# A change to a kernel

A Trainium2 kernel in Tile. Each change is traced through the code before it is run; then its result is given, and at the end why.

## The inputs

From the reference program:

~~~python
D_MODEL = 1024
BATCH = 1
SEQ = 1024
DEPTH = 1
CHUNK = 64
D_MIX = D_MODEL
GDN_HEADS = 4
GDN_HEAD_DIM = 128
GDN_WIDTH = GDN_HEADS * GDN_HEAD_DIM
SC_WIDTH = D_MIX - GDN_WIDTH
SC_GROUPS = 8
GDN_CONV = 4
SC_CONV = 3
D_FF = -(-8 * D_MODEL // (3 * 256)) * 256
RMS_EPS = 1e-6
L2_EPS = 1e-6
Q_OFF = 0
K_OFF = GDN_WIDTH
V_OFF = 2 * GDN_WIDTH
Z_OFF = 3 * GDN_WIDTH
A_OFF = 4 * GDN_WIDTH
BETA_OFF = A_OFF + GDN_HEADS
SCB_OFF = BETA_OFF + GDN_HEADS
SCC_OFF = SCB_OFF + SC_WIDTH
SCH_OFF = SCC_OFF + SC_WIDTH
D_IN = SCH_OFF + SC_WIDTH
kernel_name = "hybrid_gdn_shortconv_adaln_block"
_drawn_inputs = setup_inputs
def setup_inputs(seed: int = 0) -> dict:
    key = jax.random.key(seed)
    ks = jax.random.split(key, 20)
    f32 = jnp.float32
    nrm = lambda k, shape, scale: jax.random.normal(k, shape, f32) * scale
    dt = jnp.exp(jax.random.uniform(ks[8], (DEPTH, GDN_HEADS), f32, math.log(1e-3), math.log(1e-1)))
    return {
        "x": nrm(ks[0], (BATCH, SEQ, D_MODEL), 1.0),
        "c": nrm(ks[1], (BATCH, D_MODEL), 1.0),
        "w_ada": nrm(ks[2], (DEPTH, D_MODEL, 6 * D_MODEL), 0.5 * D_MODEL ** -0.5),
        "b_ada": nrm(ks[3], (DEPTH, 6 * D_MODEL), 0.02),
        "norm1_w": 1.0 + nrm(ks[4], (DEPTH, D_MODEL), 0.02),
        "w_in": nrm(ks[5], (DEPTH, D_MODEL, D_IN), D_MODEL ** -0.5),
        "conv_qkv_w": nrm(ks[6], (DEPTH, GDN_CONV, 3 * GDN_WIDTH), GDN_CONV ** -0.5),
        "A_log": jnp.log(jax.random.uniform(ks[7], (DEPTH, GDN_HEADS), f32, 1.0, 16.0)),
        "dt_bias": dt + jnp.log(-jnp.expm1(-dt)),
        "gdn_norm_w": 1.0 + nrm(ks[9], (DEPTH, GDN_HEAD_DIM), 0.02),
        "conv_short_w": nrm(ks[10], (DEPTH, SC_CONV, SC_WIDTH), SC_CONV ** -0.5),
        "w_out": nrm(ks[11], (DEPTH, D_MIX, D_MODEL), D_MIX ** -0.5),
        "norm2_w": 1.0 + nrm(ks[12], (DEPTH, D_MODEL), 0.02),
        "w_gate": nrm(ks[13], (DEPTH, D_MODEL, D_FF), D_MODEL ** -0.5),
        "w_up": nrm(ks[14], (DEPTH, D_MODEL, D_FF), D_MODEL ** -0.5),
        "w_down": nrm(ks[15], (DEPTH, D_FF, D_MODEL), D_FF ** -0.5),
        "norm_f_w": 1.0 + nrm(ks[16], (D_MODEL,), 0.02),
    }
def setup_inputs(seed=0):
    import zlib
    import numpy as np
    out = dict(_drawn_inputs(seed))
    spreads = {}
    factors = {'norm1_w': 5.691, 'gdn_norm_w': 64.0, 'norm2_w': 53.549, 'norm_f_w': 8.744}
    for name, (base, spread) in spreads.items():
        noise = np.random.default_rng([zlib.crc32(name.encode()), seed]).standard_normal(out[name].shape)
        drawn = base * np.exp(spread * noise) if base else spread * noise
        out[name] = __import__('jax').numpy.asarray(drawn.astype(out[name].dtype))
    for name, factor in factors.items():
        out[name] = (out[name] * factor).astype(out[name].dtype)
    return out
~~~

## The kernel

This version passes the check below. Parts that the changes do not touch are left out, as marked.

~~~python
import threading
from contextlib import ExitStack
import concourse.bass as bass
import concourse.tile as tile
from concourse import mybir
from concourse.masks import make_identity
from concourse._compat import with_exitstack
F32 = mybir.dt.float32
F32R = mybir.dt.float32r
BF16 = mybir.dt.bfloat16
AF = mybir.ActivationFunctionType
ALU = mybir.AluOpType
# ... lines 13 to 17 left out
D = 1024
KB = 8
# ... lines 20 to 66 left out
):
# ... lines 68 to 84 left out
    PE, DVE, ACT, POOL, SP = (Ordered(n, e) for n, e in (
        ("pe", nc.tensor), ("dve", nc.vector), ("act", nc.scalar), ("pool", nc.gpsimd), ("sp", nc.sync)))
# ... lines 87 to 98 left out
    cst = ctx.enter_context(tc.tile_pool(name="cst", bufs=1))
    hp_ = ctx.enter_context(tc.tile_pool(name="hp", bufs=1))
    wst = ctx.enter_context(tc.tile_pool(name="wst", bufs=1))
    psp = ctx.enter_context(tc.tile_pool(name="psp", bufs=1, space=PSUM))
    drp = ctx.enter_context(tc.tile_pool(name="drp", bufs=1, space=DRAM))
# ... lines 104 to 121 left out
    x2t_scr = drp.tile([KB, P, HT], F32, name="x2t_scr", tag="x2t_scr")
# ... lines 123 to 127 left out
    ones_r = cst.tile([P, P], F32R, name="ones", tag="ones")
    ones = ones_r.bitcast(F32)
# ... lines 130 to 132 left out
    warm = cst.tile([P, 1], F32, name="warm", tag="warm")
# ... lines 134 to 157 left out
    def dma(out, in_):
        SP.dma_start(out=out, in_=in_)
# ... lines 160 to 169 left out
    def split(raw, hi, lo, eng, hi_eng=ACT):
        cpy(hi_eng, hi, raw)
        eng.tensor_tensor(lo, raw, hi.bitcast(F32), ALU.subtract)
# ... lines 173 to 212 left out
    def norm_rs(t, pool, tag, jt="junk", rs=None):
# ... lines 214 to 219 left out
        p1 = rsqrt_pow(rs, st[:, 1:2], 1)
# ... lines 221 to 223 left out
    for i, t in enumerate(x0):
        rs, sq, p0, p1 = norm_rs(t, sp, "n1")
# ... lines 226 to 236 left out
    accs = {m: psp.tile([P, HT], F32, name=nm("acc"), tag=f"b{i}") for i, m in enumerate(heads01)}
# ... lines 238 to 251 left out
    class Sim:
# ... lines 253 to 291 left out
        def region(self, ap):
# ... lines 293 to 302 left out
            lo = hi = f0
            for s, n in dims[1:]:
                if s < 0:
                    lo += s * (n - 1)
                else:
                    hi += s * (n - 1)
            return name, p0, p0 + dims[0][1], lo, hi + 1, ap.space == bass.MemoryType.DRAM
        def cost(self, eng, op, a, k):
            outs, ins = [], []
            pos = [v for v in a if hasattr(v, "tensor")]
            if "out" in k:
                outs.append(k["out"])
            else:
                outs.append(pos.pop(0))
            ins += pos
            for n, v in k.items():
                if n != "out" and hasattr(v, "tensor"):
                    (outs if n == "accum_out" else ins).append(v)
# ... lines 321 to 332 left out
            elif eng == "act":
                big = max([n] + [v.free_size() for v in ins])
                busy = 0.15 + (0.1 if hasattr(k.get("scale"), "tensor") else 0.0) + big * 0.0007 + (0.19 if "accum_out" in k else 0.0)
                lat = busy + 0.25
                func = [v for v in a if isinstance(v, type(AF.Silu)) and v in (AF.Silu, AF.Exp, AF.Ln)] if op == "activation" else []
                if func:
                    table = str(func[0]).split(".")[-1]
# ... lines 340 to 355 left out
        def ready(self, eng, outs, ins):
            t = 0.0
            for w, aps in ((True, outs), (False, ins)):
                for ap in aps:
                    name, p0, p1, f0, f1, dram = self.region(ap)
                    for a in self.acc.get(name, ()):
                        if (w or a[5]) and a[0] < p1 and p0 < a[1] and a[2] < f1 and f0 < a[3]:
                            if eng == "pe" and a[6] == "pe" or dram and w or eng == "dma" and w and a[5] and a[6] == "dma":
# ... lines 364 to 366 left out
        def record(self, eng, outs, ins, end, read_end):
            for w, aps in ((False, ins), (True, outs)):
                for ap in aps:
                    name, p0, p1, f0, f1, dram = self.region(ap)
                    l = self.acc.setdefault(name, [])
                    if w and not dram:
                        l[:] = [a for a in l if not (p0 <= a[0] and a[1] <= p1 and f0 <= a[2] and a[3] <= f1)]
                    elif not w:
                        l[:] = [a for a in l if a[5] or not (a[6] == eng and p0 <= a[0] and a[1] <= p1 and f0 <= a[2] and a[3] <= f1)]
                    l.append([p0, p1, f0, f1, end if w else read_end, w, eng])
# ... lines 377 to 385 left out
        def start_of(self, way):
            eng, (outs, ins, busy, lat, table), at = way
            if at is None:
                at = way[2] = self.ready("dma" if lat is None else eng, outs, ins) + MARGIN.get(eng, 0.0)
            t = max(at, self.t[eng])
            return t + 1.28 if table and table != self.table else t
        def data_time(self, aps):
            t = 0.0
            for ap in aps:
                name, p0, p1, f0, f1, _ = self.region(ap)
                for a in self.acc.get(name, ()):
                    if a[5] and a[0] < p1 and p0 < a[1] and a[2] < f1 and f0 < a[3]:
# ... lines 398 to 409 left out
        def settle(self):
            again = True
            while again:
# ... lines 413 to 421 left out
        def run(self):
            while True:
                self.settle()
                best, cand = None, []
                for task in self.tasks:
# ... lines 427 to 432 left out
                    cand.append((prio(task), t, task["n"], r[1][r[2]], task))
# ... lines 434 to 454 left out
                self.idle.setdefault(eng, []).append((self.t[eng], t, busy, task["name"], "", outs[0].tensor.name))
                self.t[eng] = t + busy
                self.now = max(self.now, t)
                self.record("dma" if lat is None else eng, outs, ins, end, rd)
# ... lines 459 to 471 left out
    g1c, b2c, s2c, g5c = (mod_c[:, 8 * i:8 * i + 8] for i in range(4))
# ... lines 473 to 479 left out
    for t, at in [(x0[0], 7.9), (x0[1], 9.4), (x0[2], 11.1), (x0[3], 12.3)] + [(cols_a, 5.0), (nb1, 9.7), (c_act, 4.0), (c_bc, 7.2)]:
        sim.acc[t.tensor.name] = [[0, P, 0, 1 << 30, at, True, None]]
# ... lines 482 to 497 left out
    def ecopy(dst, src):
        sim.either([("act", "copy", nc.scalar.copy, (dst, src), {}), ("dve", "tensor_copy", nc.vector.tensor_copy, (dst, src), {})])
    def escale(dst, src, col):
        sim.either([("act", "activation", nc.scalar.activation, (dst, src, AF.Copy), dict(scale=col)),
                    ("dve", "tensor_scalar", nc.vector.tensor_scalar, (dst, src, col, None, ALU.mult), {})])
    def esplit(src, hi, lo):
        ecopy(hi, src)
        DVE.tensor_tensor(lo, src, hi.bitcast(F32), ALU.subtract)
# ... lines 506 to 512 left out
    def load0():
        for k in range(KB):
            t = wa[k] = was.tile(wap, [P, 2, D], F32, "wa")
            for s_ in (1, 0):
                dma(t[:, s_], w_mod[k, :, s_])
            done.add(("wa", k))
            t = wrs.tile(sp, [P, 768], F32, "wr")
            dma(t, w_in0[k])
# ... lines 521 to 523 left out
    def sums0():
        cb = c_bc.rearrange("p a b c -> p (a b c)")
        for k in range(KB):
# ... lines 527 to 529 left out
            for s_, col in ((1, s1c), (0, b1c)):
                r = mods[:, 2 * k + s_:2 * k + s_ + 1]
                DVE.scalar_tensor_tensor(t[:, s_], t[:, s_], 1.0, cb, ALU.mult, ALU.mult, accum_out=r)
                if s_:
                    ACT.activation(s1c[:, k:k + 1], r, AF.Identity, bias=nb1[:, k:k + 1], scale=n1c[:, k:k + 1])
# ... lines 535 to 550 left out
    def h_make(k, h, ps, first=None):
        hf = hfs.tile(sp, [P, HT], F32, "hf")
        ACT.activation(h[:, 0, :], ps, AF.Identity, bias=b1c[:, k:k + 1], scale=s1c[:, k:k + 1])
        if first is not None:
            first[k] = h
        if first and k:
            ACT.activation(hf, ps, AF.Identity, bias=b1c[:, k:k + 1], scale=s1c[:, k:k + 1])
        else:
            sim.either([("act", "activation", nc.scalar.activation, (hf, ps, AF.Identity), dict(bias=b1c[:, k:k + 1], scale=s1c[:, k:k + 1])),
                        ("dve", "tensor_scalar", nc.vector.tensor_scalar, (hf, ps, s1c[:, k:k + 1], b1c[:, k:k + 1], ALU.mult, ALU.add), {})])
        free(ps)
        DVE.tensor_tensor(h[:, 1, :], hf, h[:, 0, :].bitcast(F32), ALU.subtract)
        free(hf)
    def wsplit0():
        for k in range(KB):
# ... lines 566 to 570 left out
            DVE.tensor_tensor(u[:, 1, :], wr[k], u[:, 0, :].bitcast(F32), ALU.subtract)
            free(wr[k])
            whl[k] = u
    def acc0():
        for _ in range(HEAT[2]):
            mm(heat[:, 0:P], ones, ident)
        for k in range(KB):
# ... lines 578 to 581 left out
            for wi, xi, m in ways:
# ... lines 583 to 588 left out
                if k == KB - 1 and xi == 1:
                    done.add(("acc", m))
            free(whl[k])
    def evac_qkv(ps, m, hf):
# ... lines 593 to 607 left out
        if a == 2:
            vT[hd, hf] = vts.tile(b1p, [P, HT], F32, "vT")
            ACT.activation(vT[hd, hf], cv, AF.Silu)
        else:
            ACT.activation(qkT[hd, hf][:, 1 - a, :], cv, AF.Silu)
        free(cv)
        done.add(("qkv"[a], hd, hf))
    def setup():
        sim.wait(lambda: "loads0" in done)
        dma(ct, consts)
        dma(hv[:, 0:4], A_log[0].partition_broadcast(P))
        dma(hv[:, 4:8], dt_bias[0].partition_broadcast(P))
        wabr = raw((P, KB, 8))
        dma(flat(wabr), w_ab)
        dma(c_scr, c_bc.rearrange("p a b c -> p (a b c)"))
# ... lines 623 to 625 left out
        DVE.tensor_tensor(wab[:, :, 8:16], wabr, wab[:, :, 0:8].bitcast(F32), ALU.subtract)
        free(wabr)
        done.add("wab")
    def first_evac(m):
        sim.wait(lambda: "cols_b" in done and "b1" in done and ("acc", m) in done)
        evac_qkv(accs[m], m, 0)
    def ab_phase(hf):
        sim.wait(lambda: "wab" in done and H[KB - 1][0] is not None and (hf == 0 or "h1" in done))
        ps = bank(chb, "ab")
# ... lines 635 to 645 left out
        lo = cst.tile([P, 4, 8], F32, name=nm("ablo"), tag="ablo", bufs=1)
        ab = cst.tile([P, 4, 8], F32, name=nm("ab"), tag="ab", bufs=1)
        DVE.tensor_copy(lo, ptv[:, :, 8:16])
        DVE.tensor_tensor(ab, ptv[:, :, 0:8], lo, ALU.add)
# ... lines 650 to 663 left out
        ACT.activation(eb, ab[:, :, 4:8], AF.Exp, scale=-1.0)
# ... lines 665 to 691 left out
        DVE.tensor_tensor(g_lo, flat(G), g_hi.bitcast(F32), ALU.subtract)
        dlt = sm("dlt")
        DVE.tensor_tensor(flat(dlt), pg[:, 16:32], flat(G), ALU.subtract)
# ... lines 695 to 700 left out
    def h1_load():
        sim.wait(lambda: "loads0" in done)
        for j in range(4):
            t = xp.tile([P, 2, HT], F32, name=nm("xt"), tag="x", bufs=8)
            dma(t, x_t[2 * j:2 * j + 2, :, HT:D].rearrange("k p c -> p k c"))
            x1t.append(t)
# ... lines 707 to 711 left out
        ps = bank(chb, "RS")
        mm(ps, ones, flat(dg))
# ... lines 714 to 718 left out
    def h1_work():
        sim.wait(lambda: "x1" in done)
        while h1_left:
            k = h1_left.pop(0)
# ... lines 723 to 726 left out
            DVE.scalar_tensor_tensor(h[:, 1, :], hf, b1c[:, k:k + 1], h[:, 0, :].bitcast(F32), ALU.add, ALU.subtract)
# ... lines 728 to 762 left out
    def ev_b(i):
        def ev(ps, hf):
# ... lines 765 to 768 left out
            dma(y_scr[4 + i, :, hf * HT:(hf + 1) * HT], cv)
# ... lines 770 to 772 left out
    def ev_z(h):
        def ev(ps, hf):
            zs = cvs.tile(b1p, [P, HT], F32, "zs")
            ACT.activation(zs, ps, AF.Silu)
            free(ps)
            dma(z_scr[h, :, hf * HT:(hf + 1) * HT], zs)
# ... lines 779 to 781 left out
    def tiles_of(kind, i, halves):
        if kind == "q":
            def start():
                sim.wait(lambda: "b1" in done)
                live[0] += 1
                qkT[i, halves[0]] = qks.tile(b1p, [P, 2, HT], F32, "qkT")
            return [((m0 + i) * P, halves, lambda ps, hf, m=m0 + i: evac_qkv(ps, m, hf), start if m0 == MT_K else None)
                    for m0 in (MT_K, MT_Q, MT_V)]
        if kind == "z":
            return [(Z_COL + i * P, halves, ev_z(i), None)]
        return [(SCC_COL + i * P, halves, ev_c(i), None), (SCH_COL + i * P, halves, ev_h(i), None),
                (SCB_COL + i * P, halves, ev_b(i), None)]
    todo = [(n[0], int(n[1]), (0, 1) if n[2] == "2" else (int(n[2]),)) for n in TASKS]
    items, in_flight, ready_u = [], [0], [0]
    def may(kind, halves):
        return (halves == (0,) or "h1" in done) and (kind != "q" or qks.slots)
    def loader():
        sim.wait(lambda: "loads0" in done)
        while todo:
            sim.wait(lambda: any(may(kd_, hv_) for kd_, _, hv_ in todo))
            kind, i, halves = todo.pop(next(n for n, (kd_, _, hv_) in enumerate(todo) if may(kd_, hv_)))
            for c0, hs, evac, start in tiles_of(kind, i, halves):
                if start:
                    start()
                it = dict(us=[None, None], halves=hs, evac=evac, last=c0)
                items.append(it)
                for n in range(2):
# ... lines 809 to 811 left out
                    dma(flat(r), w_in[(c0 if c0 < AB_COL else c0 - 8) // P, :, n * HT:(n + 1) * HT])
                    sim.spawn(split_unit, lambda: PR["hurry"] if ready_u[0] < 2 else PR["split"], it, n, r)
        done.add("loaded")
    def split_unit(it, n, r):
        u = hls.tile(wst, [P, 2, 4, P], F32R, "u")
        ecopy(u[:, 0], r)
        DVE.tensor_tensor(u[:, 1], r, u[:, 0].bitcast(F32), ALU.subtract)
# ... lines 819 to 822 left out
    def fill():
        while True:
# ... lines 825 to 827 left out
            it = items.pop(0)
            for hf in it["halves"]:
                ps = bank(dense, "acc")
                for k in range(KB):
                    sim.wait(lambda: H[k][hf] is not None and it["us"][k // 4] is not None)
                    u = it["us"][k // 4]
                    if hf == it["halves"][0] and k % 4 == 0:
                        ready_u[0] -= 1
                    for n, (wi, xi) in enumerate(((0, 0), (0, 1), (1, 0))):
                        mm(ps, u[:, wi, k % 4, :], H[k][hf][:, xi, :], k == 0 and n == 0, k == KB - 1 and n == 2)
                    if not items and "loaded" in done and hf == it["halves"][-1]:
                        done.add(("hfree", k))
                    if hf == it["halves"][-1] and k % 4 == 3:
                        free(u)
                sim.spawn(it["evac"], PR["evac"], ps, hf)
            if not any(0 in x["halves"] for x in items) and not any(0 in x[2] for x in todo) and "h0" not in done:
                done.add("h0")
        done.add("filled")
        for m in M_ORD:
            ps = bank(dense, "o")
            us, sl = (us0, us1)[m // 4], slice(m % 4 * P, (m % 4 + 1) * P)
            for n, k in enumerate(KORD):
                sim.wait(lambda: k in us and k in Y[0])
                for j, (ui, yi) in enumerate(((0, 0), (0, 1), (1, 0))):
                    mm(ps, us[k][ui][:, sl], Y[0][k][yi], n == 0 and j == 0, n == KB - 1 and j == 2)
            sim.spawn(ev_o, PR["evac"], ps, m)
    M_ORD = (4, 5, 6, 7, 0, 1, 2, 3)
    sq_acc = []
    def ev_o(ps, m):
# ... lines 857 to 860 left out
        if not sq_acc:
            sq_acc.append(wst.tile([P, HT], F32, name=nm("sq"), tag="aacc", bufs=1))
            ACT.activation(sq_acc[0], x_, AF.Square, scale=1.0 / 32.0)
            return
        r = raw()
        ACT.activation(r, x_, AF.Square, scale=1.0 / 32.0)
# ... lines 867 to 869 left out
    def ada():
        sim.wait(lambda: 1 in sc_)
        cb = wst.tile([P, D], F32, name=nm("cb"), tag="gate", bufs=1)
        dma(cb, c_scr)
        for b in range(4):
            for m in range(KB):
                for ch in range(2):
                    cs = slice(ch * HT, (ch + 1) * HT)
                    r = raw()
                    dma(r, w_mod[m, :, b + 2, cs])
# ... lines 880 to 886 left out
            elif b == 1:
                DVE.tensor_tensor(db2, b2c[:, 4:8], b2c[:, 0:4], ALU.subtract)
                for a in (0, 1):
                    DVE.tensor_tensor(db3[:, a:a + 1], b2c[:, 6 + a:7 + a], b2c[:, 4 + a:5 + a], ALU.subtract)
# ... lines 891 to 911 left out
    def decays(hf, h, rows, dec):
# ... lines 913 to 923 left out
        for t in range(4):
            ACT.activation(L[:, t, :], L[:, t, :], AF.Exp, bias=st["G"][:, t, h:h + 1], scale=-1.0)
# ... lines 926 to 929 left out
    def stage_a(hf, h, dl, T, dec):
# ... lines 931 to 960 left out
        for r in range(4):
            dma(dl[r * 16 + h * 4:r * 16 + h * 4 + 4, :].rearrange("t (a b) -> a t b", a=32),
# ... lines 963 to 1047 left out
    def gdn(hf):
# ... lines 1049 to 1069 left out
        dma(flat(A), dl)
# ... lines 1071 to 1076 left out
        dma(dx, flat(A))
# ... lines 1078 to 1101 left out
        VV = gt("A", (P, 2, 4, P))
        V, V1 = VV[:, 0], VV[:, 1]
        POOL.memset(VV, 0.0)
        for t in range(4):
            qs = gt("qs")
            if t:
                POOL.memset(V[64:128], 0.0)
            for cc in range(2):
                r0 = 64 * cc
                rv, ro = slice(r0, r0 + 64), slice(64 - r0, 128 - r0)
                W = V1 if cc else V
                first, last = hf == t == cc == 0, hf == cc == 1 and t == 3
                if first:
                    ecopy(V[rv], u[rv, :, t, :])
                    POOL.memset(qs[ro], 0.0)
                else:
# ... lines 1118 to 1120 left out
                    DVE.tensor_tensor(W[rv], u[rv, :, t, :], v3(pA, 4)[rv], ALU.subtract)
                    if cc:
                        ecopy(V[rv], V1[rv])
                    ecopy(qs[ro], v3(pA, 4)[ro])
                    free(pA)
                if not last:
                    pK = bank(chb, "K")
                    for h in heads:
                        mm(pK[:, tsl(h)], T[h]["kt"][:, t, :], W[:, h, :])
# ... lines 1130 to 1137 left out
            for h in heads:
                mm(pO[:, tsl(h)], T[h]["at"][:, t, :], V[:, h, :])
# ... lines 1140 to 1153 left out
    def zload(hf, h):
        sim.wait(lambda: ("z", h, hf) in done)
        zt = zts[h, hf] = gt("Tt", (P, HT))
        dma(zt, z_scr[h, :, hf * HT:(hf + 1) * HT])
    def output(hf, h, T):
# ... lines 1159 to 1172 left out
        py = bank(chb, "y")
# ... lines 1174 to 1178 left out
        if hf:
            hi, lo = gt("at", (P, HT), F32R), gt("kt", (P, HT), F32R)
            esplit(zt, hi, lo)
            Y[1][h] = (hi, lo)
        else:
            dma(y_scr[h, :, 0:HT], zt)
# ... lines 1185 to 1192 left out
    def w_unit(k, ch, take, out_):
        r = raw()
        dma(r, wout[k * P:(k + 1) * P, ch * HT:(ch + 1) * HT])
        hi, lo = take()
        if k < 4:
            escale(hi, r, gnc)
            DVE.scalar_tensor_tensor(lo, r, gnc, hi.bitcast(F32), ALU.mult, ALU.subtract)
        else:
            esplit(r, hi, lo)
        free(r)
        out_[k] = (hi, lo)
    def load_y(k, hf, take):
        sim.wait(lambda: ("sc", k - 4, hf) in done or k < 4 and ("y", hf, k) in done)
        r = raw()
        dma(r, y_scr[k, :, hf * HT:(hf + 1) * HT])
        hi, lo = take()
        esplit(r, hi, lo)
        free(r)
        Y[hf][k] = (hi, lo)
# ... lines 1212 to 1219 left out
    def take_lx(n):
        def take():
            sim.wait(lambda: all(("uw", 1, h) in done for h in heads))
            if len(xbd) == 1:
                xbd.append(gp.tile([P, 4, HT], F32R, name="wu", tag="xbd", bufs=1))
# ... lines 1225 to 1229 left out
    def series(jobs):
        while jobs:
            job = jobs.pop(0)
# ... lines 1233 to 1238 left out
    def w_out_units():
        sim.wait(lambda: "loaded" in done and len(Y[0]) > 5)
        jobs = [(w_unit, k, 1, take_lx(n) if n < 4 else take_hl, us1) for n, k in enumerate(KORD)]
        jobs += [(w_unit, k, 0, wait_slot(("hfree", n), n, 1), us0) for n, k in enumerate(KORD)]
# ... lines 1243 to 1250 left out
    def coordinator():
# ... lines 1252 to 1264 left out
        xbd.append(gp.tile([P, 16, P], F32, name="xbd", tag="xbd", bufs=1))
# ... lines 1266 to 1274 left out
        pools["x2"] = tc.tile_pool(name="x2p", bufs=1, side="right", reuse_waits="tile")
        x2p = pools["x2"].__enter__()
        for t in range(NT):
            x2.append(x2p.tile([P, D], F32, name=f"x2_{t}", tag=f"x2_{t}"))
        for i, m in enumerate(M_ORD):
            sim.wait(lambda: len(us1) + len(us0) > min(5 + i, 12))
            dma(x2[m], x_t[m])
# ... lines 1282 to 1286 left out
    for f, key in ((load0, "load0"), (sums0, "sums0"), (xh0, "h0"), (wsplit0, "w0"), (acc0, "acc")):
# ... lines 1288 to 1292 left out
        sim.spawn(ab_phase, PR["ab"], hf)
        sim.spawn(gdn, PR["chain"], hf)
    for _ in range(2):
        sim.spawn(h1_work, PR["h1"])
    sim.spawn(loader, PR["split"])
    sim.spawn(fill, PR["fill"])
    sim.spawn(ada, PR["ada"])
    sim.spawn(coordinator, PR["x2"])
    for f in (y0, w_out_units, y1):
        sim.spawn(f, PR["y0"])
    sim.run()
    mover[0], chain[0] = None, seq
    g_ctx, x2_ctx = pools["g"], pools["x2"]
    def gt(tag, shape=(P, 4, P), bufs=2):
        return gp.tile(list(shape), F32, name=nm(tag), tag=tag + "0", bufs=1)
    pe = seq
    def pmm(o, l, r, s_, e_, more=False):
        pe("pe", PE.matmul(o, l, r, start=s_, stop=e_, skip_group_check=more))
    def bank_tile(b, name):
        return psp.tile([P, HT], F32, name=nm(name), tag=f"b{b % 8}")
    HN = HT // 2
# ... lines 1314 to 1323 stand in the diff
    sq = {0: sq_acc[0]}
    sq_new = [None]
    def add_sq():
        if sq_new[0] is not None:
            DVE.tensor_tensor(sq[1], sq[1], sq_new[0], ALU.add)
            sq_new[0] = None
    def evict(m, ps):
        add_sq()
        DVE.scalar_tensor_tensor(x2h(m, 1), ps, g1c[:, m:m + 1], x2h(m, 1), ALU.mult, ALU.add)
        if 1 not in sq:
            sq[1] = wst.tile([P, HT], F32, name=nm("sq"), tag="aacc", bufs=1)
            ACT.activation(sq[1], x2h(m, 1), AF.Square, scale=1.0 / 32.0)
# ... lines 1336 to 1342 stand in the diff
        for t in range(4):
            pmm(ps[:, t:t + 1], sq[hf][:, t * P:(t + 1) * P], ones[:, 0:1], True, True)
    def row_root(hf):
        ps = st_[hf]
        st = cst.tile([P, 8], F32, name=nm("st"), tag="n2", bufs=2)
        rs = st[:, 4:8]
        if hf:
            ACT.activation(st[:, 0:4], ps[:, 0:4], AF.Sqrt, bias=eps_c)
            DVE.reciprocal(rs, st[:, 0:4])
        else:
            DVE.tensor_scalar(st[:, 0:4], ps[:, 0:4], EPS, None, ALU.add)
            rsqrt_pow(rs, st[:, 0:4], 4)
        dg = st_[hf] = raw_t([P, 4, P])
        DVE.tensor_tensor(dg, bc1(ident, 4), bc2(rs, P), ALU.mult)
    RSb = {}
    def row_bc(hf, b):
        RSb[hf] = bank_tile(b, "RS")
        pmm(RSb[hf], ones, flat(st_[hf]), True, True)
    def scale(m, hf):
        DVE.scalar_tensor_tensor(x2h(m, hf), x2h(m, hf), s2c[:, m:m + 1], RSb[hf], ALU.mult, ALU.mult)
# ... lines 1363 to 1372 stand in the diff
            c0 = m * P + 32 * pb
            dst = v[hf * HT:(hf + 1) * HT, c0:c0 + 32].rearrange("(fb i) j -> i fb j", i=32)
            yield dst, t[32 * pb:32 * pb + 32, :].rearrange("i (fb j) -> i fb j", j=32)
    def turn0(m):
        t = raw_t()
        DVE.transpose(t, x2h(m, 0))
        for dst, src in rows_of(t, m, 0):
            dma(dst, src)
    def h_first(m):
        h = H[m][0] = h_slot(m, 0)
        halves(x2h(m, 0), h[:, 0, :], h[:, 1, :], b2c[:, m:m + 1])
    fq = {}
    def inner_half(a):
        if not fq:
            fq["t"] = gp.tile([P, 2, HT], F32, name="qf12", tag="A0", bufs=1), gp.tile([P, 2, HN], F32, name="qf3", tag="qs0", bufs=1)
        t = fq["t"]
        pa, pb = x2h(4 + a, 0), x2h(6 + a, 0)
        f1, f2, f3 = fq[a] = t[0][:, a, 0:HN], t[0][:, a, HN:HT], t[1][:, a]
        DVE.tensor_tensor(f1, pa[:, HN:HT], pa[:, 0:HN], ALU.subtract)
        DVE.tensor_tensor(f2, pb[:, HN:HT], f1, ALU.subtract)
        DVE.tensor_tensor(f3, pb[:, HN:HT], pa[:, HN:HT], ALU.subtract)
    def inner_split(i):
        for a in (0, 1):
            f, q = fq[a][i], tq[f"q{i + 1}"]
            halves(f, q[:, 0, a, :], q[:, 1, a, :], (None, b2c[:, 6 + a:7 + a], db3[:, a:a + 1])[i])
    def inner_last(a):
        t = wst.tile([P, 2, HN], F32, name=nm("qt"), tag="aacc", bufs=1)
        DVE.tensor_tensor(t, H[6 + a][0][:, :, 0:HN].bitcast(F32), tq["q2"][:, :, a, :].bitcast(F32), ALU.subtract)
        DVE.tensor_tensor(t[:, 0], t[:, 0], t[:, 1], ALU.add)
        q4 = H[4 + a][0][:, :, HN:HT]
        split(t[:, 0], q4[:, 0], q4[:, 1], DVE, DVE)
    e_raw, e_u = {}, {}
    def early_load():
        e2 = gp.tile([P, 2, 4, P], F32, name="er2", tag="A0", bufs=1)
        e_raw.update({(0, 0): cst.tile([P, 4, P], F32, name=nm("er"), tag="ct"), (0, 1): raw_t([P, 4, P]),
# ... lines 1408 to 1445 stand in the diff
    xq = None
    NP = NF // 2
    class Weights:
        def __init__(self, p):
            self.p, self.m, self.both = p, {}, {}
        def load(self, half):
            p = self.p
            if p == 0:
                t = [mp.tile([P, 4, 2, P], F32, name=nm("R"), tag="gl", bufs=4) for _ in range(2)]
            else:
                R = xq.tile([P, 2, 4, 2, P], F32, name=nm("R"), tag="R", bufs=2)
                t = [R[:, 0], R[:, 1]]
            for q, src in enumerate((wgate, wup)):
                dma(t[q].rearrange("p k f c -> p k (f c)"),
                    src[half * HT:(half + 1) * HT, p * 256:(p + 1) * 256].rearrange("(kk p) c -> p kk c", p=P))
            for f in range(2):
                n = f"A{f + 1}{half + 1}"
                self.m[n] = [t[q][:, :, f, :] for q in range(2)]
                if p:
                    self.both[n] = R[:, :, :, f, :]
        def new(self, n):
# ... lines 1467 to 1469 left out
        def sum(self, n, q_, a, b, op):
            if n in self.m:
                pass
            elif n == "S3":
                self.m[n], self.both[n] = self.m["A21"], self.both.get("A21")
            elif n == "S4":
# ... lines 1476 to 1483 left out
        def sum_n(self, n, q_=(0, 1)):
            self.sum(n, q_, *{"S1": ("A21", "A22", ALU.add), "S2": ("S1", "A11", ALU.subtract),
                          "S3": ("A11", "A21", ALU.subtract), "S4": ("A12", "S2", ALU.subtract)}[n])
        def cast(self, n, q):
            u = slot()
            ACT.copy(u[:, 0], self.m[n][q])
            self.u = getattr(self, "u", {})
            self.u.setdefault(n, [None, None])[q] = u
        def low(self, n, q):
            u = self.u[n][q]
            DVE.tensor_tensor(u[:, 1], self.m[n][q], u[:, 0].bitcast(F32), ALU.subtract)
        def mat(self, n):
            for q in range(2):
                self.cast(n, q)
                self.low(n, q)
        def inner_sums(self):
# ... lines 1500 to 1502 left out
            DVE.tensor_tensor(L[:, 1], L[:, 0], g[:, 0:2], ALU.subtract)
            DVE.tensor_tensor(L[:, 3], g[:, 0:2], u[:, 0:2], ALU.subtract)
            DVE.tensor_tensor(L[:, 2], g[:, 2:4], L[:, 1], ALU.subtract)
            Lf = L.rearrange("p s k c -> p (s k) c")
            self.iu = [None] * 4
            self.src = [g, Lf[:, 0:4], Lf[:, 4:8], u[:, 2:4]]
        def inner_cast(self, i):
            u = self.iu[i] = slot()
            ACT.copy(u[:, 0] if i < 3 else u[:, 0, 2:4], self.src[i])
        def inner_low(self, i):
            u = self.iu[i]
            hi, lo = (u[:, 0], u[:, 1]) if i < 3 else (u[:, 0, 2:4], u[:, 1, 2:4])
            DVE.tensor_tensor(lo, self.src[i], hi.bitcast(F32), ALU.subtract)
# ... lines 1516 to 1522 left out
    B = {"B11": [H[k][0] for k in range(4)], "B21": [H[k][0] for k in range(4, 8)]}
    for n in ("T1", "T2", "T3", "T4", "B22"):
        B[n] = [None] * 4
    def t_make(n, k, src, col=None):
        t = B[n][k] = h_slot(k + (4 if n == "B22" else 0), 1) if n in ("T1", "B22") else \
            mp.tile([P, 2, HT], F32R, name=nm(n), tag=f"{n}_{k}", bufs=1)
        halves(src, t[:, 0, :], t[:, 1, :], col)
    def part(n, q):
        W[0].cast(n, q)
        W[0].low(n, q)
    W = {0: Weights(0)}
    bk = {p: [{n: 6 * p + 2 * j + q for j, n in enumerate("XYZ")} for q in (0, 1)] for p in range(NP)}
    c = {p: {} for p in range(NP)}
    def run(p, s, q_=(0, 1)):
        b, an, bn, first = STEPS[s]
        if first and 0 in q_:
            for q in (0, 1):
                bk[p][q][b] = bank_tile(bk[p][q][b], "acc")
        for q in q_:
            u, ps = W[p].u[an][q], bk[p][q][b]
            for k in range(4):
                x_ = B[bn][k]
                for n, (wi, xi) in enumerate(((0, 0), (0, 1), (1, 0))):
# ... lines 1546 to 1554 left out
    def inner(p, ms):
        if p not in iw:
            x_, yz = bank_tile(bk[p][0]["Y"], "acc"), bank_tile(bk[p][1]["Y"], "acc")
            iw[p] = dict(yz=yz, y=yz[:, 0:HN], z=yz[:, HN:HT], x=x_[:, 0:HN])
        for m in ms:
            i, k0, d = INNER[m]
            first = m in ("m1", "m2", "m5")
            u = W[p].iu[i]
            for k in range(2):
                for n, (wi, xi) in enumerate(((0, 0), (0, 1), (1, 0))):
# ... lines 1565 to 1577 left out
    def cc(p, n):
        if p == 0 and n == "p1":
# ... lines 1580 to 1587 left out
    def keep(p, n, b):
        cc(p, n)
        for q in (0, 1):
            ACT.copy(c[p][n][q], bk[p][q][b])
# ... lines 1592 to 1594 left out
    def silu(p, n):
        ACT.activation(c[p][n][0], c[p][n][0], AF.Silu)
# ... lines 1597 to 1599 left out
    def flush():
        while pend:
            dma(*pend.pop(0))
    def store(p, n, t):
        pend.append((am_scr[p, A_IX[n]], t))
    bd = {}
    tb = {}
    def turn_load(m):
        tb[m] = wst.tile([P, HT], F32, name=nm("ti"), tag="aacc", bufs=1)
        dma(tb[m], x2t_scr[m])
    def turn1(m):
        t = cst.tile([P, HT], F32, name=nm("to"), tag="ct")
        DVE.transpose(t, tb[m])
        for dst, src in rows_of(t, m, 1):
            pend.append((dst, src))
    def raw_tile():
        return raw_t()
    def prep_load(j, get=raw_tile):
        for fi in (0, 1):
            for ch in (0, 1):
                bd[fi, ch] = get()
                dma(bd[fi, ch], wdown[(2 * j + fi) * P:(2 * j + fi + 1) * P, ch * HT:(ch + 1) * HT])
# ... lines 1622 to 1624 left out
    def prep_sums(j, get=raw_tile):
# ... lines 1626 to 1629 left out
        DVE.tensor_tensor(t1, b12, b11, ALU.subtract)
        DVE.tensor_tensor(b12, b22, b12, ALU.subtract)
        DVE.tensor_tensor(t2, b22, t1, ALU.subtract)
        DVE.tensor_tensor(t4, b21, t2, ALU.subtract)
        for n, t in (("T1", t1), ("T3", b12), ("T2", t2), ("T4", t4), ("B11", b11), ("B21", b21), ("B22", b22)):
            pend.append((bm_scr[j, B_IX[n]], t))
    def block(p, s):
        w, n = W.get(p), W.get(p + 1)
        last = p == NP - 1
        if s == 0:
            if p > 0:
                o = p - 1
                a12 = c[o]["z5"][1]
                ACT.activation(a12, bk[o][0]["X"], AF.Silu)
                DVE.tensor_tensor(a12, bk[o][1]["X"], a12, ALU.mult)
                store(o, "A12", a12)
            if w:
                w.sum_n("S1")
                w.sum_n("S2")
                for q in (0, 1):
                    w.cast("S2", q)
            if w:
                for q in (0, 1):
                    w.low("S2", q)
        elif s == 1:
            if w:
                if p < 2:
                    keep(p, "p1", "X")
                w.cast("S1", 0)
                w.cast("S1", 1)
            if p > 0:
                o = p - 1
                a11, s1, a21 = c[o]["p1"][0], c[o]["p1"][1], c[o]["u2"][0]
                DVE.tensor_tensor(a11, s1, a11, ALU.subtract)
                DVE.tensor_tensor(a21, c[o]["z5"][1], a11, ALU.subtract)
                store(o, "S2", a11)
                store(o, "S4", a21)
            if w:
                w.low("S1", 0)
                w.low("S1", 1)
                w.sum_n("S3")
        elif s == 2:
            if p < 2:
                close(p, "p1", "Y")
            else:
                close_inner(p, "p1")
            w.cast("S3", 0)
            silu(p, "p1")
            w.cast("S3", 1)
            w.low("S3", 0)
            w.low("S3", 1)
            act(p, "p1")
            store(p, "A11", c[p]["p1"][0])
            w.sum_n("S4")
        elif s == 3:
            keep(p, "u2", "X")
            w.mat("S4")
            prep_gate(p - 1)
        elif s == 4:
            keep(p, "z5", "Z")
            w.mat("A22")
            prep_sums(p - 1)
            if last:
                first_mats(0, "A11", am_scr)
        elif s == 5:
            if p:
                close(p, "z5", "X")
            if n:
                n.cast("A11", 0)
            silu(p, "z5")
            if n:
                n.cast("A11", 1)
                n.low("A11", 0)
                n.low("A11", 1)
            act(p, "z5")
            store(p, "A22", c[p]["z5"][0])
            if last:
                first_mats(1, "B11", None)
        elif s == 6:
            close(p, "u2", "Z")
# ... lines 1710 to 1712 left out
            elif n:
                n.cast("A12", 0)
# ... lines 1715 to 1719 left out
            elif n:
                n.cast("A12", 1)
                n_slot[0] += 2
                n.low("A12", 0)
                n.low("A12", 1)
            act(p, "u2")
            a11, a21, a22, s1, s3 = c[p]["p1"][0], c[p]["u2"][0], c[p]["z5"][0], c[p]["p1"][1], c[p]["u2"][1]
            DVE.tensor_tensor(s1, a21, a22, ALU.add)
            DVE.tensor_tensor(s3, a11, a21, ALU.subtract)
            store(p, "S1", s1)
            store(p, "S3", s3)
# ... lines 1731 to 1741 left out
    def group(n):
# ... lines 1743 to 1745 left out
        for j in range(n):
            if g[0] == "H":
                h = h_slot(g[1] + j, g[2])
                us.append((h[:, 0, :], h[:, 1, :]))
            else:
                t = hl_t([P, 2, HT]) if g[0] == "hl" else dp.tile([P, 2, HT], F32R, name=nm("wu"), tag="wu", bufs=8)
                us.append((t[:, 0, :], t[:, 1, :]))
        return us
    first_raw = {}
    def first_load(i, n):
        first_raw[i] = xq.tile([P, 4, HT], F32, name=nm("R"), tag="R", bufs=2)
        for j in range(4):
            dma(first_raw[i][:, j], down_src(n, j))
    def first_mats(i, n, _):
        dm[0, n] = group(4)
        for j, u in enumerate(dm[0, n]):
            split(first_raw[i][:, j], u[0], u[1], DVE)
    W[0].u = {"A11": e_u[0], "A12": e_u[1]}
    for half in (0, 1):
        W[0].load(half)
    def run0(an, bn, banks, first, q_=(0, 1), turns=False, hooks={}):
        order = [(q, k) for k in range(4) for q in q_] if turns else [(q, k) for q in q_ for k in range(4)]
        n_mm = 0
        for q, k in order:
            x_ = B[bn][k]
            for n, (wi, xi) in enumerate(((0, 0), (0, 1), (1, 0))):
                pmm(banks[q], W[0].u[an][q][:, wi, k, :], x_[:, xi, :], first and k == 0 and n == 0, k == 3 and n == 2, not first)
# ... lines 1773 to 1816 stand in the diff
    for k in range(4):
        g1 = x2h(k, 1)
# ... lines 1819 to 1831 stand in the diff
    xq.tile([P, 2, 4, 2, P], F32, name="R0", tag="R", bufs=2)
    W[1] = Weights(1)
    W[1].load(0)
    W[1].load(1)
    keep(0, "z5", "X")
    run0("A22", "T4", b0["X"], False)
    for q in (0, 1):
        W[1].cast("A11", q)
        W[1].low("A11", q)
    close(0, "p1", "Y")
    silu(0, "p1")
    for q in (0, 1):
        c2, c5 = c[0]["u2"][q], c[0]["z5"][q]
        DVE.tensor_tensor(c5, c5, b0["V"][q], ALU.add)
        DVE.tensor_tensor(c2, c2, b0["V"][q], ALU.add)
    silu(0, "z5")
    W[1].cast("A12", 0)
    W[1].cast("A12", 1)
    n_slot[0] += 2
    act(0, "p1")
    dma(am_scr[0, A_IX["A11"]], c[0]["p1"][0])
    W[1].low("A12", 0)
    W[1].low("A12", 1)
    close(0, "u2", "Z")
    silu(0, "u2")
    act(0, "z5")
    store(0, "A22", c[0]["z5"][0])
    act(0, "u2")
    a11, a21, a22, s1, s3 = c[0]["p1"][0], c[0]["u2"][0], c[0]["z5"][0], c[0]["p1"][1], c[0]["u2"][1]
    DVE.tensor_tensor(s1, a21, a22, ALU.add)
    DVE.tensor_tensor(s3, a11, a21, ALU.subtract)
    store(0, "S1", s1)
    store(0, "S3", s3)
    for p in range(1, NP):
        for s in range(7):
# ... lines 1867 to 1872 left out
            if s == 3 and p < NP - 1:
                W[p + 1] = Weights(p + 1)
                W[p + 1].load(0)
            if s == 5 and p < NP - 1:
                W[p + 1].load(1)
            if p == NP - 1 and s in (3, 5, 6):
                first_load(*{3: (0, "A11"), 5: (1, "B11"), 6: (2, "A12")}[s])
            if s != 6:
                flush()
            if s == 1 and p > 1:
                keep(p, "p1", "X")
# ... lines 1884 to 1906 left out
    def load_one(n, q, j):
        if n < len(seq_d):
            ci, ab = names[n]
            f0, nf = CHUNKS[ci]
            if j < nf:
                raws[n, q, j] = ring()
                dma(raws[n, q, j], down_src(ab[q], f0 + j))
    def split_one(n, q, j):
        if n < len(seq_d):
            ci, ab = names[n]
            nf = CHUNKS[ci][1]
            if j < nf:
# ... lines 1919 to 1921 left out
                split(raws.pop((n, q, j)), u[0], u[1], DVE)
# ... lines 1923 to 1937 left out
    ACT.activation(warm, ones[:, 0:1], AF.Sqrt)
# ... lines 1939 to 1946 left out
    ADDS = {"A11": (0, 0), "A12": (0, 0), "S2": (0, 1), "S1": (1, 1), "S4": (0, 1), "S3": (1, 1), "A22": (1, 0)}
    def prod_d(ci, s, i):
# ... lines 1949 to 1951 left out
        if first:
            bd_[b, i] = bank_tile(sets[(ci + (b != "X")) % 2][i], "dn")
        ps = bd_[b, i]
        sl = slice(i * P, (i + 1) * P)
        for j in range(nf):
            a, u = dm[ci, an][j], dm[ci, bn][j]
            for m, (ai, ui) in enumerate(((0, 0), (0, 1), (1, 0))):
                pmm(ps, a[ai][:, sl], u[ui], first and j == 0 and m == 0, j == nf - 1 and m == 2, not first)
        return ps
    def add_out(ci, s, i, ps):
# ... lines 1962 to 1965 left out
        if ci == LASTC and an == "A22" and t == NT - 1:
            DVE.reciprocal(fst[t - 1][:, 3:4], fst[t - 1][:, 2:3])
        DVE.tensor_tensor(xo[t][:, cs], xo[t][:, cs], ps, ALU.add)
        if ci == LASTC and an == "A22" and t == NT - 1:
            final(t - 1, (1,))
        if ci < LASTC or an not in ("A12", "S4", "S3", "A22"):
# ... lines 1972 to 1974 left out
        ACT.activation(junk, xo[t][:, cs], AF.Square, scale=1.0 / 32.0, accum_out=st[:, ch:ch + 1])
        if an in ("A12", "S3"):
# ... lines 1977 to 1979 left out
        elif t >= NT - 2:
            if t == NT - 1:
                final(t - 1, (0,))
            ACT.activation(st[:, 2:3], st[:, 0:1], AF.Sqrt, bias=st[:, 1:2], scale=1.0)
# ... lines 1984 to 1988 left out
    def final(t, chs=(1, 0)):
        for ch in chs:
            cs = slice(ch * HT, (ch + 1) * HT)
            dst = outs[t * P:(t + 1) * P, cs]
            if t >= NT - 2 and ch == 1:
                ACT.activation(xo[t][:, cs], xo[t][:, cs], AF.Copy, scale=fst[t][:, 3:4])
                (ACT if t == NT - 1 else SP).dma_start(out=dst, in_=xo[t][:, cs])
            else:
                DVE.scalar_tensor_tensor(xo[t][:, cs], xo[t][:, cs], fst[t][:, 3:4], nfb[:, cs], ALU.mult, ALU.mult)
                dma(dst, xo[t][:, cs])
# ... lines 1999 to 2002 left out
    def settle(k):
        while adds and adds[0][0] <= k:
            _, (ci, s, i), ps = adds.pop(0)
            add_out(ci, s, i, ps)
            if ci == LASTC and STEPSD[s][1] in ("S4", "A22"):
                t = 4 * ADDS[STEPSD[s][1]][0] + i
                if t != NT - 2:
                    finals.append((k + 2, t))
    for k, (n, i) in enumerate(slots):
        ci, s = seq_d[n]
        ps = prod_d(ci, s, i)
        adds.append((k + (4 if n == 0 else 1), (ci, s, i), ps))
        load_pair(n, i)
        if n == 0:
            dma(xo[i], x2_scr[i])
        if n == 2:
            dma(xo[4 + i], x2_scr[4 + i])
        if n == 7 and i == 0:
            prep_load(NP - 1, ring)
            dma(nfb, norm_f_w.partition_broadcast(P))
# ... lines 2023 to 2030 left out
        while finals and finals[0][0] <= k:
            final(finals.pop(0)[1])
# ... lines 2033 to 2035 left out
def _laid_out(a):
    import numpy as np
    col = lambda v: v.reshape(-1, P).T
# ... lines 2039 to 2041 left out
    d["c_cols"] = col(a["c"])
    d["cols"] = np.concatenate([col(a[n]) for n in ("norm1_w", "b_ada", "norm2_w", "gdn_norm_w", "conv_qkv_w", "conv_short_w")], axis=1)
# ... lines 2044 to 2066 left out
def kernel(**inputs):
# ... lines 2068 to 2073 left out
    for name in _ARGS:
        a = _np.ascontiguousarray(laid[name])
        arrays[f"in_{name}_dram"] = a
        args.append(nc.dram_tensor(f"in_{name}_dram", a.shape, mybir.dt.from_np(a.dtype), kind="ExternalInput").ap())
    args.append(nc.dram_tensor("out_0_dram", (1, 1024, 1024), F32, kind="ExternalOutput").ap())
# ... lines 2079 to 2082 left out
~~~

## The check

Each version is built for the chip and then run in the instruction-level simulator with its race detector on. The run must end, and the outputs must be finite and agree with the reference within bounds. A version can fail by a data race, a semaphore race, a deadlock, NaN or inf, wrong values, a read of memory that it has not written, or a refusal by the build. The simulator fills memory that was never written with NaN and refuses most reads of bytes that still belong to an earlier tile. Tile gives a tile its slot at its first write; tiles of one tag take their slots in the order in which the code first writes them, while other ready work may be reordered; a deadlock over slots is found when the kernel is built. The race detector takes semaphore waits and drains, with what follows from them, as order. Queue order serves between TensorE's matmuls and transposes, except in the row-tile case below; on another engine it does not order a compute instruction's write after an earlier compute instruction's read, whatever the distance. It also counts as data races, when nothing orders them, two engines on one PSUM bank and 32-partition quadrant, reads included; two matmuls from different row tiles of one tiling mode into one bank and quadrant; and two Pool instructions in which different Q7 cores both read or both write the same 16 partitions, the cores being counted from each operand's start partition. A wait on an engine's compute instruction covers its earlier compute instructions. Most reads of SBUF or PSUM bytes last written under another tensor's name are refused, padding included.

## Change 1, to the kernel above

~~~diff
--- before.py
+++ after.py
@@ -1314,10 +1314,12 @@
     tq = {n: hp_.tile([P, 2, 2, HN], F32R, name=n, tag=n) for n in ("q1", "q2", "q3")}
     def x2h(m, hf):
         return x2[m][:, hf * HT:(hf + 1) * HT]
-    def w_out_t(m, b):
+    def w_out_t(m, b, hook=None):
         ps = bank_tile(b, "o")
         us, sl = (us0, us1)[m // 4], slice(m % 4 * P, (m % 4 + 1) * P)
         for n, k in enumerate(KORD):
+            if n == 6 and hook:
+                hook()
             for j, (ui, yi) in enumerate(((0, 0), (0, 1), (1, 0))):
                 pmm(ps, us[k][ui][:, sl], Y[1][k][yi], n == 0 and j == 0, n == KB - 1 and j == 2)
         return ps
@@ -1336,7 +1338,11 @@
         else:
             sq_new[0] = raw_t()
             ACT.activation(sq_new[0], x2h(m, 1), AF.Square, scale=1.0 / 32.0)
-        dma(x2t_scr[m], x2h(m, 1))
+        spill.append((x2t_scr[m], x2h(m, 1)))
+    spill, low_q = [], []
+    def lows(n=0):
+        while len(low_q) > n:
+            low_q.pop(0)()
     st_, tm = {}, {}
     def row_sums(hf, b):
         ps = st_[hf] = bank_tile(b, "ss")
@@ -1363,10 +1369,10 @@
     def halves(src, hi, lo, col=None):
         if col is None:
             ACT.copy(hi, src)
-            DVE.tensor_tensor(lo, src, hi.bitcast(F32), ALU.subtract)
+            low_q.append(lambda: DVE.tensor_tensor(lo, src, hi.bitcast(F32), ALU.subtract))
         else:
             ACT.activation(hi, src, AF.Identity, bias=col, scale=1.0)
-            DVE.scalar_tensor_tensor(lo, src, col, hi.bitcast(F32), ALU.add, ALU.subtract)
+            low_q.append(lambda: DVE.scalar_tensor_tensor(lo, src, col, hi.bitcast(F32), ALU.add, ALU.subtract))
     def rows_of(t, m, hf):
         v = x2_scr.rearrange("t p d -> (t p) d")
         for pb in range(4):
@@ -1408,38 +1414,48 @@
                       (1, 0): e2[:, 0], (1, 1): e2[:, 1]})
         for (n, q), t in e_raw.items():
             dma(t, (wgate, wup)[q][n * HT:(n + 1) * HT, 0:P].rearrange("(kk p) c -> p kk c", p=P))
-    def early_mat(n):
+    def early_cast(n):
         e_u[n] = [hl_t([P, 2, 4, P]) for _ in range(2)]
         for q in range(2):
-            split(e_raw[n, q], e_u[n][q][:, 0], e_u[n][q][:, 1], DVE)
-    OB = (4, 5)
+            halves(e_raw[n, q], e_u[n][q][:, 0], e_u[n][q][:, 1])
+    OB = (0, 1, 2, 3, 0, 1, 4, 5)
+    for m in (4, 5, 6):
+        turn0(m)
     ps = w_out_t(M_ORD[0], OB[0])
     row_sums(0, 7)
     row_root(0)
+    turn0(7)
+    evict(M_ORD[0], ps)
     turn0(0)
-    evict(M_ORD[0], ps)
-    ps = w_out_t(M_ORD[1], OB[1])
-    row_bc(0, 6)
-    for m in range(1, 8):
-        turn0(m)
-    evict(M_ORD[1], ps)
-    for i in (2, 3):
-        ps = w_out_t(M_ORD[i], OB[i % 2])
-        for m in range(4 * (3 - i), 4 * (3 - i) + 4):
-            scale(m, 0)
-            h_first(m)
-        evict(M_ORD[i], ps)
-    ps = w_out_t(M_ORD[4], OB[0])
+    ps = w_out_t(M_ORD[1], OB[1], lambda: row_bc(0, 6))
+    nxt = [1, 2, 3]
+    for n, m in enumerate((4, 5, 6, 7, 0, 1, 2, 3)):
+        scale(m, 0)
+        h_first(m)
+        lows(1)
+        if nxt:
+            turn0(nxt.pop(0))
+        if n in (0, 4, 7):
+            i = {0: 1, 4: 2, 7: 3}[n]
+            evict(M_ORD[i], ps)
+            ps = w_out_t(M_ORD[i + 1], OB[i + 1])
+    lows()
     inner_half(0)
     inner_half(1)
-    for i in range(3):
-        inner_split(i)
+    inner_split(0)
+    inner_split(1)
+    lows(2)
+    evict(M_ORD[4], ps)
+    ps = w_out_t(M_ORD[5], OB[5])
+    inner_split(2)
     early_load()
-    evict(M_ORD[4], ps)
-    ps = w_out_t(M_ORD[5], OB[1])
-    early_mat(0)
-    early_mat(1)
+    early_cast(0)
+    lows()
+    early_cast(1)
+    add_sq()
+    lows(1)
     evict(M_ORD[5], ps)
+    lows()
     g_ctx.__exit__(None, None, None)
     m_ctx = tc.tile_pool(name="mp", bufs=1, side="left", reuse_waits="tile")
     mp = m_ctx.__enter__()
@@ -1773,44 +1789,56 @@
                 n_mm += 1
                 if n_mm in hooks:
                     hooks[n_mm]()
-    b0 = {n: [bank_tile(2 * j + q, "acc") for q in (0, 1)] for j, n in enumerate("XY")}
-    ps = w_out_t(M_ORD[6], OB[0])
+    def cast0(n, q):
+        W[0].cast(n, q)
+        low_q.append(lambda: W[0].low(n, q))
+    ps = w_out_t(M_ORD[6], OB[6])
     for n in ("S1", "S2", "S3", "S4"):
         W[0].sum_n(n)
     evict(M_ORD[6], ps)
-    ps = w_out_t(M_ORD[7], OB[1])
+    for d in spill:
+        dma(*d)
+    spill.clear()
     ACT.activation(warm, ones[:, 0:1], AF.Sqrt)
+    ps = w_out_t(M_ORD[7], OB[7])
     evict(M_ORD[7], ps)
     add_sq()
-    run0("A11", "B11", b0["X"], True, hooks={12: lambda: row_sums(1, 7), 20: lambda: (row_root(1), row_bc(1, 6))})
+    dma(*spill.pop())
+    b0 = {n: [bank_tile(2 * j + q, "acc") for q in (0, 1)] for j, n in enumerate("XY")}
+    run0("A11", "B11", b0["X"], True, hooks={12: lambda: row_sums(1, 7), 19: lambda: (row_root(1), row_bc(1, 6))})
     run0("A12", "B21", b0["Y"], True)
-    part("S4", 0)
+    cast0("S4", 0)
+    lows()
+    scale(4, 1)
+    for k in range(4):
+        t_make("B22", k, x2h(4 + k, 1), b2c[:, 4 + k:5 + k])
+        if k < 3:
+            scale(5 + k, 1)
+        if k == 1:
+            cast0("S4", 1)
+        lows(1)
     b0["Z"] = [bank_tile(4 + q, "acc") for q in (0, 1)]
     bk[0] = [{n: b0[n][q] for n in "XYZ"} for q in (0, 1)]
-    keep(0, "p1", "X")
-    scale(4, 1)
-    ACT.activation(warm, ones[:, 0:1], AF.Silu)
-    for k in range(4):
-        if k < 3:
-            scale(5 + k, 1)
-        t_make("B22", k, x2h(4 + k, 1), b2c[:, 4 + k:5 + k])
-        if k == 2:
-            part("S4", 1)
     run0("S4", "B22", b0["Z"], True, turns=True)
     for k in range(4):
         scale(k, 1)
+        lows()
         g0, g1 = x2h(k, 0), x2h(k, 1)
         DVE.tensor_tensor(g0, g1, g0, ALU.subtract)
         tm[k] = raw_t()
         DVE.tensor_tensor(tm[k], x2h(4 + k, 1), g0, ALU.subtract)
         t_make("T2", k, tm[k], b2c[:, 4 + k:5 + k])
+        if k == 0:
+            keep(0, "p1", "X")
         if k in (0, 1):
-            part("S2", k)
+            cast0("S2", k)
+    ACT.activation(warm, ones[:, 0:1], AF.Silu)
     run0("S2", "T2", b0["X"], False, turns=True)
     for k in range(4):
         t_make("T1", k, x2h(k, 0))
         if k in (0, 1):
-            part("S1", k)
+            cast0("S1", k)
+        lows(1)
     b0["V"] = [bank_tile(6 + q, "acc") for q in (0, 1)]
     run0("S1", "T1", b0["V"], True, turns=True)
     keep(0, "u2", "X")
@@ -1819,13 +1847,16 @@
         DVE.scalar_tensor_tensor(g1, x2h(4 + k, 1), db2[:, k:k + 1], g1, ALU.add, ALU.subtract)
         t_make("T3", k, g1)
         if k in (0, 1):
-            part("S3", k)
+            cast0("S3", k)
+        lows(1)
     run0("S3", "T3", b0["X"], False)
     for k in range(4):
         DVE.tensor_tensor(tm[k], x2h(4 + k, 0), tm[k], ALU.subtract)
         t_make("T4", k, tm[k])
         if k in (0, 1):
-            part("A22", k)
+            cast0("A22", k)
+        lows(1)
+    lows()
     x2_ctx.__exit__(None, None, None)
     xq_ctx = tc.tile_pool(name="xq", bufs=1, side="right", reuse_waits="tile")
     xq = xq_ctx.__enter__()
~~~

### Trace

1. The diff in its order.
   - `w_out_t` takes a `hook`, run at `n == 6`.
   - `evict` appends the `x2t_scr` store to `spill` instead of issuing it. `low_q` and `lows(n)` are new.
   - `halves` queues its DVE subtraction on `low_q`.
   - `early_mat` becomes `early_cast`, built on `halves`. `OB` becomes (0,1,2,3,0,1,4,5), and `turn0`, `scale`, `h_first` and `evict` are reordered.
   - `b0` is allocated later, `part` becomes `cast0`, one hook moves from 20 to 19, and `keep(0, "p1", "X")` and the Silu warm-up move. The loops making B22, T2, T1, T3 and T4 get `lows` calls.

2. Banks. `OB` gives M_ORD[0..7] = 4,5,6,7,0,1,2,3 the banks 0,1,2,3,0,1,4,5. `row_sums(0, 7)` takes bank 7 and `row_bc(0, 6)` bank 6, which the `scale(m, 0)` calls read up to n = 7. Bank 0 is reused by output 4 after `evict(M_ORD[0], ps)`. Banks 4 and 5 are evicted before `b0["Z"]` is first written. Each tag `b{n}` has one slot, so a later tile waits for the earlier one's readers. No bank has two live tiles.

3. The transposed store. `turn0(m)` must read `x2h(m, 0)` before `scale(m, 0)` overwrites it. Tiles 4, 5, 6, 7 and 0 are turned before the loop. In the loop 1, 2 and 3 are turned at n = 0, 1, 2, and scaled at n = 5, 6, 7. Every turn precedes its scale.

4. Raw tiles. Does `sq_new` block the ring? It is written at n = 0 and consumed by `add_sq` at n = 4, with `turn0(2)` and `turn0(3)` taking raw tiles between. The ring's depth is in left-out lines, but `tm[0..3]` holds four raw tiles at once, so two later ones fit if it is the same ring. `dg` meets two more, tiles 7 and 0, before `row_bc` in the hook.

5. `spill`. Seven entries are flushed after `evict(M_ORD[6], ps)`, and `spill.pop()` sends the eighth after the last evict. `scale(4, 1)` comes later, so the stored values are still unscaled. The writer and address are unchanged.

6. Tag `A0`. `inner_split(0)` and `inner_split(1)` push four entries; `lows(2)` leaves the two reading `f2`, which lies in `qf12`. Then `early_load()` writes `e2`, also tag `A0`, before those two are traced. Is that a slot cycle? `e2`'s DMAs wait for `qf12`'s last reader. That reader is a DVE subtraction needing only `f2`, its column of `b2c` and a `hi` that ACT has already made. `early_cast(0)` reads the other two raw tiles, and the two `e2` loads are last of the four. DVE needs nothing of `e2` before its `f2` entries, so no cycle appears.

7. Late binding. The lambdas in `halves` close over that call's parameters `src, hi, lo, col`, and those in `cast0` over `n, q`. No loop variable leaks. The queue is empty before `g_ctx.__exit__`, because `lows()` follows `evict(M_ORD[5], ps)`. `run0("A11", "B11", ...)` and `run0("A12", "B21", ...)` therefore find the low halves of `H[k][0]` and `e_u` written.

8. The B22 loop, with `low_q` listed. `cast0("S4", 0)` then `lows()` leaves [].
   - k = 0: `t_make` pushes B22_0; `lows(1)` pops nothing, leaving [B22_0].
   - k = 1: pushes B22_1 and then S4 q1; two are popped, leaving [S4 q1].
   - k = 2: pushes B22_2; S4 q1 is popped, leaving [B22_2].
   - k = 3: pushes B22_3; B22_2 is popped, leaving [B22_3].

   The next lines only set `b0["Z"]` and `bk[0]`, then call `run0("S4", "B22", b0["Z"], True, turns=True)`.

9. Does something drain the queue before the matmul that needs B22_3? `run0` is fully visible: its order, its loop with `pmm(..., x_[:, xi, :], ...)`, `n_mm += 1` and hooks. Hooks are empty for this call. `pmm` only issues `PE.matmul`. At k = 3 the pair `(0, 1)` reads `x_[:, 1, :]` of `B["B22"][3]`, the low half. Its subtraction is popped by the first `lows()` of the next loop, after `scale(0, 1)`, so after the whole `run0`. Tile builds dependencies in traced order, so the write becomes a write after that read: PE goes first and DVE waits for it.

10. What bytes does that read find? `h_slot` is in left-out lines, so B22_3's low half could be fresh memory or an older `H` tile. The next group settles it. In the T2 loop `lows()` runs before `t_make("T2", k, ...)`; after k = 3 the queue is [T2_3], and `run0("S2", "T2", b0["X"], False, turns=True)` follows. T2_3 is `mp.tile([P, 2, HT], F32R, ..., tag="T2_3", bufs=1)`, a new tile whose high half alone ACT has written. Its low half was never written under that name. It holds the initial NaN or bytes of a tile from a closed pool; either way the read is of unwritten or foreign data. T1 leaves T1_3 likewise and T3 leaves T3_3, each before its `run0`.

11. T4 differs: `lows()` stands after its loop, so `run0("A22", "T4", ...)` is in order. For S4, S2, S1 and S3 the weights' own low halves are popped in time, since they are pushed at k = 0 or 1.

12. Weighing. Slots, banks, spills and captures hold as far as printed. The reads of the last low half before its write are fixed by traced order on every schedule, not by timing, and Tile orders the later write after the read, so no race is expected. B22_3 comes first, with T2_3 certain to lack written bytes. The forecast is a refused read of memory not written under that tile's name; stale finite values at B22_3 would not prevent the stop at T2_3.

Verdict before the run: it reads memory that it has not written, or goes out of bounds (chance of passing: 4 in 100).

### Result

The version read memory that it had not written, or went out of bounds.

~~~text
RuntimeError: Attempt to read data for sbuf tensor h7_1_968_5454 (id: 780) accessed memory that's potentially conflicting with
  - h7_1_851_4561 (line 169, id: 683)
~~~

## Trying a fix

Steps 8 to 10 found it: tensor h7_1_968_5454 (id 780) is B22_3, whose low half `run0("S4", "B22", ...)` reads unwritten, so the bytes still belong to h7_1_851_4561 (id 683, line 169). T2_3, T1_3 and T3_3 share the slip; each `run0` needs `lows()` before it.

~~~diff
--- before.py
+++ after.py
@@ -1820,4 +1820,5 @@
     b0["Z"] = [bank_tile(4 + q, "acc") for q in (0, 1)]
     bk[0] = [{n: b0[n][q] for n in "XYZ"} for q in (0, 1)]
+    lows()
     run0("S4", "B22", b0["Z"], True, turns=True)
     for k in range(4):
@@ -1834,4 +1835,5 @@
             cast0("S2", k)
     ACT.activation(warm, ones[:, 0:1], AF.Silu)
+    lows()
     run0("S2", "T2", b0["X"], False, turns=True)
     for k in range(4):
@@ -1841,4 +1843,5 @@
         lows(1)
     b0["V"] = [bank_tile(6 + q, "acc") for q in (0, 1)]
+    lows()
     run0("S1", "T1", b0["V"], True, turns=True)
     keep(0, "u2", "X")
@@ -1850,4 +1853,5 @@
             cast0("S3", k)
         lows(1)
+    lows()
     run0("S3", "T3", b0["X"], False)
     for k in range(4):
~~~

Each of the four calls leaves `low_q` empty, so every low half is written in traced order before its matmuls. Each pops one entry whose high half and source are already made, so no tile or slot is added. The remaining risk is a second fault hidden behind the stop at B22_3, such as the moved `keep` meeting tiles made in left-out lines. The build already accepted the slots, so a pass is likely. Chance of passing: 88 in 100.

The patched version passed the check.

The pass confirms that the low halves' late writes were the fault. The patch cures it: each matmul group now follows the write of its last low half. It gives up only carrying that one queued subtraction past the group into the next loop. The three hunks for S2, S1 and S3 mend the same slip by the code, but no run tested any hunk alone. The patched version was not run on a chip.

## Why change 1 failed

The deciding rule comes from the code and the check's terms: Tile takes dependencies in traced order, so a write traced after a read waits behind it, and most reads of bytes last written under another tile's name are refused, this matmul's among them. Before the change `halves` issued its subtraction at once, ahead of every `run0`. On a chip the S4 product would use a stale low half, so harm follows from the code; this was not run.

The trace in hindsight. The forecast was right, by the real cause. Steps 8 and 9 decided it, and they hold.

The result settles step 10's doubt whether B22_3's low half was fresh or an older tile's: it is older bytes, and the run stopped there, ahead of T2_3. The same fault at T2_3, T1_3 and T3_3 follows from the code, but no run showed it; the patched version has it in none of them. Step 6's slot-cycle question closes too, since the patched version keeps that order and passes. Step 4 rested on a ring depth in left-out lines. Step 11 is wrong in one detail: the first S4 low half is queued before the loop, not at k = 0 or 1, and the `lows()` right after `cast0("S4", 0)` pops it; it is still written in time.

To carry over. When a change queues a write for later and drains the queue down to a remainder, list the queue at each consumer and check that the remainder is not an operand it reads.
